# A change to a kernel

A Trainium2 kernel in raw Bass. Each change is traced through the code before it is run; then its result is given, and at the end why.

## The inputs

From the reference program:

~~~python
D_MODEL = 1024
BATCH = 1
SEQ = 256
DEPTH = 2
CHUNK = 64
Q_BLOCK = 128
PLE_DIM = 256
D_FF = 2816
CONV_DIM = 512
CONV_GROUPS = 8
CONV_K = 3
N_HEADS = 8
NOPE_DIM = 128
ROPE_DIM = 64
V_DIM = 128
Q_LORA = 384
KV_LORA = 256
ROPE_THETA = 10000.0
EPS = 1e-6
QK_DIM = NOPE_DIM + ROPE_DIM
ATTN_SCALE = QK_DIM ** -0.5
IN_SPLITS = (CONV_DIM, CONV_DIM, CONV_DIM, Q_LORA, KV_LORA, ROPE_DIM, D_MODEL, D_MODEL)
IN_COLS = sum(IN_SPLITS)
GLA_HEADS = 4
GLA_DK = D_MODEL // 2 // GLA_HEADS
GLA_DV = D_MODEL // GLA_HEADS
GLA_GATE_RANK = 16
GLA_TAU = 16.0
GLA_CHUNK = 64
NSA_HEADS = 16
NSA_GROUPS = 4
NSA_HPG = NSA_HEADS // NSA_GROUPS
NSA_HEAD_DIM = D_MODEL // NSA_HEADS
CMP_BLOCK = 32
CMP_STRIDE = 16
CMP_HIDDEN = 256
SLC_BLOCK = 64
SLC_TOP_N = 16
WINDOW = 512
ROPE_THETA_2 = 500000.0
ROT_DIM = NSA_HEAD_DIM // 4
N_EXPERTS = 16
N_EXPERT_GROUPS = 4
EXPERTS_PER_GROUP = N_EXPERTS // N_EXPERT_GROUPS
TOP_K = 2
D_FF_EXPERT = D_MODEL // 4
DN_ALPHA = (2 * DEPTH) ** 0.25
def setup_inputs(seed=0):
    out = dict(first_inputs(seed))
    for name, value in second_inputs(seed + 1).items():
        if name != "x":
            out[name + "_2"] = value
    return out
def setup_inputs(seed=0):
    import zlib
    import numpy as np
    out = dict(_drawn_inputs(seed))
    spreads = {}
    factors = {'nsa_cmp_pe_2': 2.721}
    for name, (base, spread) in spreads.items():
        noise = np.random.default_rng([zlib.crc32(name.encode()), seed]).standard_normal(out[name].shape)
        drawn = base * np.exp(spread * noise) if base else spread * noise
        out[name] = __import__('jax').numpy.asarray(drawn.astype(out[name].dtype))
    for name, factor in factors.items():
        out[name] = (out[name] * factor).astype(out[name].dtype)
    return out
~~~

## The kernel

This version passes the check below. Parts that the changes do not touch are left out, as marked.

~~~python
import math
from contextlib import ExitStack, contextmanager
import numpy as np
import concourse.bass as bass
from concourse import mybir
F32 = mybir.dt.float32
F32R = mybir.dt.float32r
BF16 = mybir.dt.bfloat16
I32 = mybir.dt.int32
ALU = mybir.AluOpType
ACT = mybir.ActivationFunctionType
AX = mybir.AxisListType
P = 128
T = 256
TT = T // P
D = 1024
KD = D // P
# ... lines 18 to 32 left out
NE, EG = 16, 4
# ... lines 34 to 37 left out
ARENA = 16 * 1024
LINE = 128
SIDE = 256
FF_TRIPS = DFF // SIDE
HB = DFF // P
# ... lines 43 to 46 left out
QUADS = 3
ROWS_OF_QUADS = QUADS * P
# ... lines 49 to 69 left out
def offsets(widths):
    at, out = 0, {}
# ... lines 72 to 115 left out
    seen = end[None, None, :] <= pos[:, :, None]
# ... lines 117 to 124 left out
    more = np.where(g[None, :, None] < g[:, None, None], SLOT * np.arange(1, SPARE + 1)[None, None], 4.0 * T)
# ... lines 126 to 154 left out
        half = ROPE // 2
# ... lines 156 to 182 left out
        for half in range(2):
# ... lines 184 to 205 left out
def small_operands(a):
# ... lines 207 to 232 left out
    put("b_router", np.broadcast_to(a["moe_b_router_2"][None], (P, NE)))
# ... lines 234 to 241 left out
class Seen:
    def __init__(self, who, per_trip):
        self.who, self.per_trip, self.count, self.loops = who, per_trip, {}, []
    def more(self, sem, n=1, tag=""):
        key = sem.name + tag
        self.count[key] = self.count.get(key, 0) + n
        return self.at(sem, tag)
    def at(self, sem, tag=""):
        key = sem.name + tag
        value = self.count.get(key, 0)
        for label, trip in self.loops:
            step = self.per_trip.get((self.who, label, key), 0)
            if step:
                value = trip * step + value
        return value
    @contextmanager
    def loop(self, engine, label, trips):
        before = dict(self.count)
# ... lines 260 to 267 left out
def two_blocks(nc, per_trip, stream, consts, masks, smalls, x_in, p_in, pos_in, out):
    n_units = stream.shape[0]
    with ExitStack() as ctx:
# ... lines 271 to 294 left out
        arena_at = (nc.sbuf_usable_end - 4 * ARENA - LINE) // 512 * 512 + LINE
        arena = nc.alloc_sbuf_tensor_at("arena", [P, ARENA], F32, offset=arena_at)
        y_at = arena_at - 2 * 4 * KD * T
        y_both = nc.alloc_sbuf_tensor_at("y_both", [P, 2, KD, T], F32R, offset=y_at)
# ... lines 299 to 304 stand in the diff
        psa = ctx.enter_context(nc.psum_tensor("psa", [P, 4, 512], F32))
        psd = ctx.enter_context(nc.psum_tensor("psd", [P, 4, 512], F32))
        def psa_of(bank):
            return psa[:, bank, :]
        def psd_of(bank):
            return psd[:, bank, :]
        def view(at, *shape):
            n = math.prod(shape)
            v = arena[:, at:at + n]
            if len(shape) == 1:
                return v
            names = "abcd"[:len(shape)]
            return v.rearrange(f"p ({' '.join(names)}) -> p {' '.join(names)}",
                               **{c: s for c, s in zip(names, shape)})
# ... lines 319 to 375 left out
        r_s, r_b, r_sel, r_tmp = (view(11264 + 32 * i, TT * NE) for i in range(4))
        r_gt, r_ge = view(11392, 128), view(11520, 128)
        r_rank, r_grp, r_win, r_den = view(11648, 32), view(11680, 8), view(11688, 8), view(11696, 2)
        r_slot, r_at = view(11712, 8), view(11720, TT)
        r_group_rank = view(11776, 8)
# ... lines 381 to 386 stand in the diff
        x_flat = [t[:].rearrange("p k t -> p (k t)") for t in (x_hi, x_lo)]
        one_hot = x_flat[0][:, 0:TT * ROWS_OF_QUADS].rearrange("p (a s) -> p a s", a=TT)
        one_hot_f = one_hot.bitcast(F32)
        one_hot_t = x_flat[1][:, 0:QUADS * T].rearrange("p (q t) -> p q t", q=QUADS)
        slots_x = view(0, KD, ROWS_OF_QUADS)
        hid = view(3072, EG, QUADS, 2 * P)
        moe_gate, moe_side = (x32[:].rearrange("p k t -> p (k t)")[:, c:c + QUADS * SIDE].rearrange(
            "p (q c) -> p q c", q=QUADS) for c in (0, QUADS * SIDE))
        token_h, token_l = (t[:].rearrange("p k t -> p (k t)").rearrange("p (a d) -> p a d", a=TT)
# ... lines 396 to 412 stand in the diff
        nsa_rows = view(4096, TT, NHEADS, 32)
        nsa_v = view(6144, 2, TT, NG, DH)
        nsa_k32 = view(9216, 2, 2, T)
# ... lines 416 to 492 left out
        token_out, token_hi = sem("token_out"), sem("token_hi")
        logits_out, tokens_known = sem("logits_out"), sem("tokens_known")
        scores_ready = sem("scores_ready")
        group_won, ranked, slots_known = sem("group_won"), sem("ranked"), sem("slots_known")
        gates_ready, gates_out = sem("gates_ready"), sem("gates_out")
        mix_known = sem("mix_known")
        runs_known = sem("runs_known")
# ... lines 500 to 503 left out
        gathered, slots_act, slots_dve = sem("gathered"), sem("slots_act"), sem("slots_dve")
        one_hot_turned, one_hot_copied = sem("one_hot_turned"), sem("one_hot_copied")
# ... lines 506 to 514 left out
        def scattered(tt, half):
            return scatter_banks[2 * half + tt].rearrange("p (a t) -> p a t", a=2)
# ... lines 517 to 522 left out
        def four(half, acc=psa):
            return acc[:, 2 * half:2 * half + 2, :].rearrange("p a (b t) -> p (a b) t", b=2)
        @block.sync
        def _(sp):
# ... lines 527 to 531 left out
            def fetch(at):
                s = ring[0] % SLOTS
                ring[0] += 1
                for c, landed in zip(UNIT_HALVES, (raw_full[s], raw_rest[s])):
                    sp.wait_ge(lo_done, seen.more(lo_done))
                    sp.dma_start(raw[:, s, c], stream[at, :, c]).then_inc(landed, 16)
            def experts(at, layer):
                units_before = at - MOE_UNITS * layer
                for n in range(SETS):
# ... lines 541 to 547 left out
                    for i in range(2):
                        sp.dma_start(moe_w[:, EG * place + 2 * i:EG * place + 2 * i + 2, :].rearrange("p g c -> p (g c)"),
                                     stream[at + 2 * n + i]).then_inc(set_in[place], 16)
# ... lines 551 to 613 left out
        def _(act):
# ... lines 615 to 617 left out
            def step(ins):
                ins.then_inc(act_step, 1)
                act.wait_ge(act_step, seen.more(act_step))
            def split_hi():
# ... lines 622 to 625 left out
                act.activation(w_hi[:, s, UNIT_HALVES[0]], raw[:, s, UNIT_HALVES[0]], ACT.Copy).then_inc(hi_done, 1)
                act.wait_ge(raw_rest[s], seen.more(raw_rest[s], 16))
                act.activation(w_hi[:, s, UNIT_HALVES[1]], raw[:, s, UNIT_HALVES[1]], ACT.Copy).then_inc(hi_done, 1)
            def split_x(pieces, src, hi, to=0):
                for a, b in pieces:
                    act.wait_ge(x32_ready, seen.more(x32_ready))
                    act.activation(hi[:, to + a:to + b, :], src[:, a:b, :], ACT.Copy).then_inc(xh_ready, 1)
            def operand_piece(j, gains, hi):
                act.wait_ge(norm_in, seen.more(norm_in))
                for k in (2 * j, 2 * j + 1):
                    ins = act.activation(hi[:, k, :], h[:, k, :], ACT.Copy, scale=gains[:, k:k + 1])
# ... lines 637 to 659 left out
            def token_norm(i, z, banks, split=False):
# ... lines 661 to 680 left out
                def high(j):
                    lo, hi = PIECES[j]
                    act.activation(x_hi[:, lo:hi, :], h[:, lo:hi, :], ACT.Copy).then_inc(xh_ready, 1)
# ... lines 684 to 699 left out
            def feed_forward(gains, to):
# ... lines 701 to 703 left out
                for i in range(FF_TRIPS):
                    acc = hidden_banks(i)
                    act.wait_ge(unit_done, seen.more(unit_done, tag="result"))
                    act.activation(act_gate[:], acc[:, 0:2, T:2 * T], ACT.Copy).then_inc(low_copied, 1)
# ... lines 708 to 711 left out
                    act.activation(side[:, 0, :], acc[:, 2, T:2 * T], ACT.Copy).then_inc(low_copied, 1)
                    act.wait_ge(unit_done, seen.more(unit_done, tag="result"))
                    act.activation(side[:, 1, :], acc[:, 3, T:2 * T], ACT.Copy).then_inc(low_copied, 1)
                    split_hi()
                    act.wait_ge(side_ready, seen.more(side_ready))
                    act.activation(hid_both[:, 2 * i:2 * i + 2, 0, :], side[:], ACT.Copy).then_inc(hid_hi, 1)
# ... lines 718 to 726 left out
            def moe(last):
                def tokens_hi(half):
                    for tt in range(TT):
                        act.wait_ge(token_out, seen.more(token_out))
                        act.activation(token_h[:, tt, 512 * half:512 * half + 512], token_banks[2 * half + tt],
                                       ACT.Copy).then_inc(token_hi, 1)
                def silu(i):
# ... lines 734 to 740 left out
                    act.activation(moe_gate[:, q, :], run_banks[e % 2][q][:, 0:SIDE], ACT.Silu).then_inc(moe_silu, 1)
                def hidden_copied(i):
                    act.wait_ge(moe_turned, seen.more(moe_turned))
                    act.activation(hid[:, i // QUADS, i % QUADS, :], turn_banks[i % 4], ACT.Copy).then_inc(moe_hid_copied, 1)
                def out_hi(half):
                    for q in range(QUADS):
# ... lines 747 to 750 left out
                        act.activation(y_h[:, q, 512 * half:512 * half + 512], run_banks[half][q],
                                       ACT.Copy).then_inc(moe_out_hi, 1)
                def copied(n):
                    act.wait_ge(set_in[n % PLACES], seen.more(set_in[n % PLACES], 2 * 16))
                    if n >= 2:
                        act.wait_ge(set_done, before + n - 1)
                    for i in range(2):
                        act.activation(copies[n % 2][:, 2 * i, :],
                                       moe_w[:, bass.ds(groups[i] + EG * (n % PLACES), 1), :].rearrange("p a c -> p (a c)"),
                                       ACT.Copy).then_inc(act_copied, 1)
                before = SETS if last else 0
                act.wait_ge(logits_out, seen.more(logits_out))
                act.activation(r_s, psd[:, 0, 0:TT * NE], ACT.Sigmoid).then_inc(scores_ready, 1)
                tokens_hi(0)
                tokens_hi(1)
                act.preload_act_table(ACT.Silu)
# ... lines 767 to 779 stand in the diff
                    if e < EG and behind == K_SETS - 1:
                        for i in range(QUADS * e, QUADS * e + QUADS):
                            silu(i)
                    if 0 < e <= EG and behind == 0:
# ... lines 784 to 794 left out
            def attention(items, scale, probs, probs_t):
                act.preload_act_table(ACT.Exp)
                for t in range(items + 4):
                    if 0 <= t - 2 < items:
                        act.wait_ge(t_done, seen.more(t_done))
                        act.activation(probs_t[t % 2], psd[:, t % 2, 0:384], ACT.Copy).then_inc(pt_ready, 1)
# ... lines 801 to 808 left out
                    if 0 <= t - 4:
                        i = t - 4
                        act.wait_ge(pv_done, seen.more(pv_done))
                        act.activation(y_hi[:, i, :], psd[:, 2 + i % 2, 0:T], ACT.Copy).then_inc(xh_ready, 1)
# ... lines 813 to 816 left out
            for l in range(DEPTH):
# ... lines 818 to 844 left out
                units(2, lambda j: act.activation(q_n[:, 4 * j:4 * j + 4, :], four(j), ACT.Copy).then_inc(act_evac, 1))
                units(1, lambda j: act.activation(keys_n, psd[:].rearrange("p a (b t) -> p (a b) t", b=2),
                                                  ACT.Copy).then_inc(act_evac, 1))
# ... lines 848 to 853 left out
                act.activation(x_hi[:, 6:8, :], p_all[:, bass.ds(l * 2, 2), :], ACT.Copy).then_inc(act_out, 1)
                feed_forward(gain("ple"), y_hi)
                units(2, lambda j: act.activation(g_mla[:, 4 * j:4 * j + 4, :], four(j), ACT.Copy).then_inc(gate_out, 1))
# ... lines 857 to 913 left out
            for a in range(2):
# ... lines 915 to 919 left out
                act.activation(by_block(y_hi, a)[:, :, 60:62], pe_both, ACT.Copy).then_inc(xh_ready, 1)
# ... lines 921 to 939 left out
            act.activation(nsa_pt, four(1, psd), ACT.Copy).then_inc(pt_copied, 1)
# ... lines 941 to 947 left out
            for t in range(0, items + 6, 2):
# ... lines 949 to 954 left out
                if t >= 8 and t % 4 == 0:
                    i = (t - 8) // 4
                    act.wait_ge(o_summed, seen.more(o_summed))
                    act.activation(y_hi[:, i, :], psd[:, 2 + i % 2, 0:T], ACT.Copy).then_inc(xh_ready, 1)
                if 0 <= t - 2 < items:
                    act.wait_ge(t_done, seen.more(t_done))
                    act.activation(nsa_probs_t[:, (t - 2) % 4], psd[:, 0, 0:384], ACT.Copy).then_inc(pt_ready, 1)
# ... lines 962 to 967 left out
        def _(dve):
# ... lines 969 to 971 left out
            def step(ins):
                ins.then_inc(dve_step, 1)
                dve.wait_ge(dve_step, seen.more(dve_step))
            def mark(signal):
                dve.drain().then_inc(signal, 1)
            def settle():
                dve.drain()
            def split_lo():
                s = ring[0] % SLOTS
                ring[0] += 1
                for c in UNIT_HALVES:
                    dve.wait_ge(hi_done, seen.more(hi_done))
                    dve.tensor_tensor(w_lo[:, s, c], raw[:, s, c], w_hi[:, s, c], ALU.subtract).then_inc(lo_done, 1)
            def split_lo_half(half):
                s, c = ring[0] % SLOTS, UNIT_HALVES[half]
                dve.wait_ge(hi_done, seen.more(hi_done))
                dve.tensor_tensor(w_lo[:, s, c], raw[:, s, c], w_hi[:, s, c], ALU.subtract).then_inc(lo_done, 1)
                ring[0] += half
            def split_x(pieces, src, hi, lo, to=0):
                for a, b in pieces:
                    dve.wait_ge(xh_ready, seen.more(xh_ready))
                    dve.tensor_tensor(lo[:, to + a:to + b, :], src[:, a:b, :], hi[:, to + a:to + b, :],
                                      ALU.subtract).then_inc(x_ready, 1)
# ... lines 995 to 1012 left out
            def token_norm(i, z, banks, chunks, split=False):
# ... lines 1014 to 1020 left out
                for tt in range(TT):
                    dve.tensor_scalar(normal(tt, 0), z(tt, 0), tok_mv[:, tt, 0:1], tok_rstd[:, tt:tt + 1],
                                      ALU.subtract, ALU.mult).then_inc(first_normal, 1)
# ... lines 1024 to 1055 left out
            def feed_forward(gains, to):
# ... lines 1057 to 1059 left out
                for i in range(FF_TRIPS):
# ... lines 1061 to 1076 left out
                    dve.tensor_tensor(hid_both[:, k, 1, :], side[:], hid_both[:, k, 0, :], ALU.subtract).then_inc(hid_ready, 1)
                def output(b):
                    if b < KD - 1:
                        dve.wait_ge(bank_done, seen.more(bank_done))
                    else:
                        dve.wait_ge(unit_done, seen.at(unit_done, "result"))
# ... lines 1083 to 1107 left out
            def attention(items, scale, probs):
                for t in range(items + 5):
                    if 0 <= t - 5:
                        i = t - 5
                        dve.wait_ge(xh_ready, seen.more(xh_ready))
                        dve.tensor_tensor(y_lo[:, i, :], psd[:, 2 + i % 2, 0:T], y_hi[:, i, :],
                                          ALU.subtract).then_inc(o_done, 1)
# ... lines 1115 to 1141 left out
            for l in range(DEPTH):
# ... lines 1143 to 1258 left out
                dve.tensor_tensor(x_lo[:, 6:8, :], p_all[:, bass.ds(l * 2, 2), :], x_hi[:, 6:8, :],
                                  ALU.subtract).then_inc(x_ready, 1)
# ... lines 1261 to 1322 left out
            dve.tensor_tensor(gla_t.rearrange(by_chunk, c=CHUNK),
                              b_c[:, :, CHUNK - 1:CHUNK].broadcast_to([P, n_c, CHUNK]), b_c,
                              ALU.subtract).then_inc(for_act, 1)
# ... lines 1326 to 1343 left out
            settle()
# ... lines 1345 to 1376 left out
            def two_heads_normed(half):
                settle()
# ... lines 1379 to 1398 left out
            def beats(score, n_x, rank):
                def at(t, mine):
                    v = t[:, 0:n_x * EG].rearrange("p (x e) -> p x e", e=EG)
                    v = v.unsqueeze(3) if mine else v.unsqueeze(2)
                    return v.broadcast_to([P, n_x, EG, EG])
                full = slice(0, n_x * EG * EG)
                gt, ge = (t[:, full].rearrange("p (x j i) -> p x j i", j=EG, i=EG) for t in (r_gt, r_ge))
                dve.tensor_tensor(ge, at(score, False), at(score, True), ALU.is_ge)
                step(dve.tensor_tensor(gt, at(score, False), at(score, True), ALU.is_gt))
# ... lines 1408 to 1410 left out
                step(dve.tensor_reduce(rank, r_gt[:, full].rearrange("p (x i) -> p x i", i=EG), AX.X, ALU.add))
            def moe(last):
                by_token = "p (a e) -> p a e"
                x_e = "p (x e) -> p x e"
                def tokens_lo(half):
                    c = slice(512 * half, 512 * half + 512)
                    for tt in range(TT):
                        dve.wait_ge(token_hi, seen.more(token_hi))
                        ins = dve.tensor_tensor(token_l[:, tt, c], token_banks[2 * half + tt],
                                                token_h[:, tt, c].bitcast(F32), ALU.subtract)
                    return ins
                def hidden(i):
# ... lines 1423 to 1426 left out
                    dve.scalar_tensor_tensor(moe_side[:, q, :], moe_gate[:, q, :], slot_gates[:, q, e:e + 1],
                                             run_banks[e % 2][q][:, SIDE:2 * SIDE], ALU.mult, ALU.mult).then_inc(moe_hid, 1)
                def copied(n):
                    dve.wait_ge(set_in[n % PLACES], seen.more(set_in[n % PLACES], 2 * 16))
                    if n >= 2:
                        dve.wait_ge(set_done, (SETS if last else 0) + n - 1)
                    for i in range(2):
                        dve.tensor_copy(copies[n % 2][:, 2 * i + 1, :],
                                        moe_w[:, bass.ds(groups[i] + EG * (n % PLACES), 1), :].rearrange(
                                            "p a c -> p (a c)")).then_inc(dve_copied, 1)
                def out_lo(half):
                    c = slice(512 * half, 512 * half + 512)
                    for q in range(QUADS):
                        dve.wait_ge(moe_out_hi, seen.more(moe_out_hi))
                        dve.tensor_tensor(y_l[:, q, c], run_banks[half][q], y_h[:, q, c].bitcast(F32),
                                          ALU.subtract).then_inc(moe_out_lo, 1)
                def moments(half):
                    for tt in range(TT):
                        dve.wait_ge(z_done, seen.more(z_done))
                        moments_of([(tt, scatter_banks[2 * half + tt])], half)
                dve.wait_ge(scores_ready, seen.more(scores_ready))
                bias = small("b_router").unsqueeze(1).broadcast_to([P, TT, NE])
                step(dve.tensor_tensor(r_b.rearrange(by_token, a=TT), r_s.rearrange(by_token, a=TT), bias, ALU.add))
                beats(r_b, TT * NE // EG, r_rank)
                step(dve.scalar_tensor_tensor(r_tmp, r_rank, 2.0, r_b, ALU.is_lt, ALU.mult))
                step(dve.tensor_reduce(r_grp, r_tmp.rearrange(x_e, e=EG), AX.X, ALU.add))
                beats(r_grp, TT, r_group_rank)
                step(dve.tensor_scalar(r_win, r_group_rank, 1.0, None, ALU.is_lt))
                dve.sem_inc(group_won, 1)
                win = r_win.rearrange(by_token, a=TT)
                step(dve.tensor_tensor(r_place, const("places").rearrange("p (n g) -> p n g", n=2).unsqueeze(2).broadcast_to(
# ... lines 1458 to 1464 stand in the diff
                                  in_group.unsqueeze(1).unsqueeze(3).broadcast_to([P, EG, EG, SPARE]),
                                  const("more").rearrange("p (g f m) -> p g f m", g=EG, f=EG), ALU.is_gt)
                step(dve.tensor_tensor(r_slot, rank, r_win, ALU.mult))
                dve.tensor_reduce(r_spare, r_more, AX.X, ALU.add)
                step(dve.tensor_reduce(r_at, r_slot.rearrange(by_token, a=TT), AX.X, ALU.add))
# ... lines 1470 to 1472 left out
                step(dve.tensor_reduce(r_offset, r_far, AX.X, ALU.add))
                step(dve.scalar_tensor_tensor(r_offset, r_at, float(SLOT), r_offset, ALU.is_ge, ALU.mult))
                step(dve.tensor_tensor(r_at, r_near, r_offset, ALU.add))
                dve.wait_ge(ids_ready, seen.more(ids_ready))
# ... lines 1477 to 1482 stand in the diff
                dve.tensor_copy(run_group, r_group).then_inc(runs_known, 1)
                tokens_lo(1).then_inc(tokens_known, 1)
# ... lines 1485 to 1490 stand in the diff
                step(dve.tensor_tensor(r_sel, r_sel, r_s, ALU.mult))
                step(dve.tensor_reduce(r_den, r_sel.rearrange(by_token, a=TT), AX.X, ALU.add))
# ... lines 1493 to 1503 stand in the diff
                    e, behind = divmod(n - 1, K_SETS)
                    if e < EG and behind == K_SETS - 1:
                        for i in range(QUADS * e, QUADS * e + QUADS):
# ... lines 1507 to 1517 left out
            token_norm(1, scattered, turn_rest, 2, split=True)
# ... lines 1519 to 1531 left out
            def block_low(a):
                dve.wait_ge(xh_ready, seen.more(xh_ready))
                for i0 in (0, 8):
                    lo, hi = (by_block(part, a)[:, i0:i0 + 8, 0:60].rearrange("p i (c g) -> p i c g", g=NG)
                              for part in (y_lo, y_hi))
                    dve.tensor_tensor(lo, block_tokens(a, i0), hi, ALU.subtract)
                dve.tensor_tensor(by_block(y_lo, a)[:, :, 60:62], pe_both, by_block(y_hi, a)[:, :, 60:62],
                                  ALU.subtract).then_inc(x_ready, 1)
# ... lines 1540 to 1615 left out
            step(dve.tensor_reduce(top, rows_s, AX.X, ALU.max))
            dve.tensor_tensor(rows_s, rows_s, top.unsqueeze(2).broadcast_to([P, nrow, 16]),
                              ALU.subtract).then_inc(for_act, 1)
            rope_keys(0, nsa_ks, pair(3))
            dve.wait_ge(act_out, seen.more(act_out))
            step(dve.tensor_reduce(total, rows_p, AX.X, ALU.add))
# ... lines 1622 to 1632 left out
            def nsa_maximum(t):
                dve.wait_ge(s_done, seen.more(s_done))
                dve.tensor_reduce(nsa_top[:, t % 4, 0:1], psa[:, t % 4, 0:P], AX.X, ALU.max, negate=True)
# ... lines 1636 to 1644 left out
            for t in range(0, items + 6, 2):
# ... lines 1646 to 1657 left out
                if t >= 8 and t % 4 == 0:
                    i = (t - 8) // 4
                    dve.wait_ge(xh_ready, seen.more(xh_ready))
                    dve.tensor_tensor(y_lo[:, i, :], psd[:, 2 + i % 2, 0:T], y_hi[:, i, :],
                                      ALU.subtract).then_inc(o_done, 1)
# ... lines 1663 to 1668 left out
        def _(pe):
# ... lines 1670 to 1678 left out
            def settle(leave=0):
                while len(pending) > leave:
                    signal = pending.pop(0)
                    pe.wait_ge(signal, seen.more(signal))
            def product(out, w, x, first, last, weights_move=False):
                (wh, wl), (xh, xl) = w, x
                for n, (a, b) in enumerate(((wh, xh), (wh, xl), (wl, xh))):
                    lhs, rhs = (b, a) if weights_move else (a, b)
                    ins = pe.matmul(out, lhs, rhs, start=first and n == 0, stop=last and n == 2,
                                    skip_group_check=True)
# ... lines 1689 to 1734 left out
            def keep_warm(n, bank):
                for _ in range(n):
                    pe.matmul(bank, zero[:, 0:P], zero[:], start=True, stop=True, skip_group_check=True)
            def residual(out, tt, ks, first=False):
                for n, k in enumerate(ks):
                    pe.matmul(out[:, n * P:n * P + P], h[:, k, tt * P:tt * P + P], ident,
                              start=first and n == 0, stop=False, is_transpose=True, skip_group_check=True)
# ... lines 1742 to 1767 left out
            def feed_forward(operand=x):
                def gate_up(acc, part, waits=()):
                    def high(j, ks):
                        for k in ks:
                            pe.matmul(acc[:, 2 * part + j, :], parts(s, (2 * k + j) * P, (2 * k + j + 1) * P)[0],
                                      operand[2][:, :, k, :], start=k == 0, stop=False, skip_group_check=True)
                    def low(j, ks):
                        for k in ks:
                            ins = pe.matmul(acc[:, 2 * part + j, 0:T], parts(s, (2 * k + j) * P, (2 * k + j + 1) * P)[1],
                                            operand[0][:, k, :], start=False, stop=k == KD - 1, skip_group_check=True)
# ... lines 1778 to 1789 left out
                scaled, made = seen.at(gate_scaled), seen.at(side_ready)
# ... lines 1791 to 1801 left out
                hid_before = seen.at(hid_ready)
                for u in range(FF_TRIPS):
                    s = take()
                    first, after = PER_UNIT * u, PER_UNIT * u + PER_UNIT
                    for b in range(first // HB, (after - 1) // HB + 1):
                        out = output_bank(b)
                        here = range(max(first, b * HB), min(after, b * HB + HB))
                        for place in here:
                            k, at = place - b * HB, place - first
# ... lines 1811 to 1815 left out
                            pe.matmul(out, parts(s, at * P, at * P + P)[0], hid_both[:, k], start=k == 0, stop=False,
                                      skip_group_check=True)
                        for place in here:
                            k, at = place - b * HB, place - first
                            ins = pe.matmul(out[:, 0:T], parts(s, at * P, at * P + P)[1], hid_both[:, k, 0, :],
                                            start=False, stop=k == HB - 1, skip_group_check=True)
# ... lines 1822 to 1828 left out
            def moe():
                tri, w = const("earlier"), small("w_router").rearrange("p (k e) -> p k e", k=KD)
                for j, piece in enumerate(PIECES):
                    ready = (even_normed, odd_normed)[j % 2]
                    pe.wait_ge(ready, seen.more(ready))
                    for k in range(*piece):
                        for tt in range(TT):
                            ins = pe.matmul(psd[:, 0, tt * NE:tt * NE + NE], h[:, k, tt * P:tt * P + P], w[:, k, :],
                                            start=k == 0 and tt == 0, stop=k == KD - 1, skip_group_check=True)
# ... lines 1838 to 1844 left out
                keep_warm(4, psa_of(2))
                pe.wait_ge(group_won, seen.more(group_won))
                n = TT * EG
                pe.matmul(psa[:, 1, 0:n], tri, r_win, start=True, stop=False, skip_group_check=True)
                pe.matmul(psa[:, 1, EG:n], ones, r_win[:, 0:EG], start=False, stop=False, skip_group_check=True)
                for tt in range(TT):
                    ins = pe.matmul(psa[:, 1, n:n + EG], ones, r_win[:, tt * EG:tt * EG + EG], start=False, stop=tt == 1,
                                    skip_group_check=True)
                ins.then_inc(ranked, 1)
# ... lines 1854 to 1871 stand in the diff
                    sets[0] += 1
                    pe.wait_ge(set_in[n % PLACES], seen.more(set_in[n % PLACES], 2 * 16))
                    return n
# ... lines 1875 to 1884 left out
                def by_runs(n, q, out, x_of, first, last):
# ... lines 1886 to 1888 left out
                    for k in range(2):
                        for j in range(4):
                            ins = pe.matmul(out[SLOT * j:SLOT * j + SLOT, :], x_of(k, j), weights_of(n, q, j, k),
                                            start=first and k == 0, stop=last and k == 1, skip_group_check=True)
                    return ins
                def gate_up(e, m, behind=None):
                    n = take_set()
                    if e == 0:
# ... lines 1897 to 1902 stand in the diff
                        if q == QUADS - 1:
                            ins.then_inc(set_done, 1)
                        elif m == K_SETS - 1:
# ... lines 1906 to 1908 left out
                def turn(i):
                    pe.wait_ge(moe_hid, seen.more(moe_hid))
                    if i == 0:
                        pe.wait_ge(one_hot_copied, seen.more(one_hot_copied))
                    if i >= 2:
                        pe.wait_ge(moe_hid_copied, copied + i - 1)
# ... lines 1915 to 1917 left out
                def down(half, e, behind=None):
                    n = take_set()
                    for q in range(QUADS):
                        if half == 0:
                            pe.wait_ge(moe_hid_copied, copied + QUADS * e + q + 1)
                        ins = by_runs(n, q, run_banks[half][q],
# ... lines 1924 to 1931 left out
                def scatter(piece, q):
                    half, tt = piece // 2, piece % 2
                    for y_part in (y_h, y_l):
                        ins = pe.matmul(scatter_banks[piece], one_hot_t[:, q, tt * P:tt * P + P],
                                        y_part[:, q, 512 * half:512 * half + 512],
                                        start=False, stop=q == QUADS - 1 and y_part is y_l, skip_group_check=True)
                    return ins
                copied = seen.at(moe_hid_copied)
                gate_up(0, 0)
                pe.wait_ge(slots_act, seen.at(slots_act) + K_SETS - 1)
                pe.wait_ge(slots_dve, seen.at(slots_dve) + K_SETS - 1)
# ... lines 1943 to 1953 stand in the diff
                ins.then_inc(one_hot_turned, 1)
                for e in range(EG):
                    for m in range(K_SETS):
# ... lines 1957 to 1962 left out
                for e in range(EG):
                    down(1, e)
                    if e == 0:
                        pe.wait_ge(moe_out_lo, seen.more(moe_out_lo, QUADS))
                        for piece in range(4):
                            residual(scatter_banks[piece], piece % 2, range(4 * (piece // 2), 4 * (piece // 2) + 4),
# ... lines 1969 to 1980 left out
            def diagonal(out, mask):
                by_tile = "p (x c) -> p x c"
                pe.matmul(out.rearrange(by_tile, c=P)[:, 0:3:2, :], ident_bf[:],
                          mask_bf[:, mask * 384:mask * 384 + 384].rearrange(by_tile, c=P)[:, 0:3:2, :], start=True,
                          stop=False, skip_group_check=True)
            def attention(items, mask, scores, lhs_v, probs, probs_t, meanwhile):
                def score(t):
                    out = psa[:, (t + 2) % 4, 0:384]
                    diagonal(out, mask)
                    for tt in range(TT):
                        keys = P * (tt + 1)
                        terms = scores(t, tt, keys)
                        for n, (a, b) in enumerate(terms):
                            ins = pe.matmul(out[:, P * tt:P * tt + keys], a, b, start=False,
                                            stop=tt == 1 and n == len(terms) - 1, skip_group_check=True)
# ... lines 1996 to 2001 left out
                def weigh(t):
# ... lines 2003 to 2007 left out
                    pe.matmul(out, v0, probs_t[t % 2][:, 0:T], start=True, stop=False, skip_group_check=True)
                    pe.matmul(out[:, P:T], v1, probs_t[t % 2][:, T:384], start=False, stop=True,
                              skip_group_check=True).then_inc(pv_done, 1)
                for t in range(items + 3):
                    if t < items:
                        score(t)
                    if t == 2:
                        settle()
# ... lines 2016 to 2022 left out
            keep_warm(44, psa_of(2))
            seen.more(norm_in, 4)
            seen.more(sq_ready)
            for l in range(DEPTH):
# ... lines 2027 to 2038 left out
                settle(1)
# ... lines 2040 to 2042 left out
                settle(2)
                columns([block_of(b, psd) for b in range(KD)], 2, y)
                pending.append(act_evac)
                settle(1)
# ... lines 2047 to 2058 left out
                settle(1)
# ... lines 2060 to 2078 left out
                settle()
# ... lines 2080 to 2084 left out
                pe.wait_ge(norm_in, seen.at(norm_in) - 2)
# ... lines 2086 to 2101 left out
            for k in range(KD):
                part = slice(LOW * (k % 4), LOW * (k % 4) + LOW)
                ins = pe.matmul(psd[part, 0, 0:T], w_low[:, k, :], h[:, k, :], start=k < 4, stop=k >= 4,
                                skip_group_check=True)
# ... lines 2106 to 2168 left out
            for i in range(GH):
                for dv in range(2):
                    v0 = i * GDV + dv * P
                    for tt in range(TT):
                        pe.matmul(psa[:, i, dv * T + tt * P:dv * T + tt * P + P], gla_v[:, tt, v0:v0 + P],
                                  gla_scores[:, 2 * i + tt, :], start=dv == 0 and tt == 0, stop=False,
                                  skip_group_check=True)
# ... lines 2176 to 2389 left out
~~~

## The check

Each version is built for the chip and then run in the instruction-level simulator with its race detector on. The run must end, and the outputs must be finite and agree with the reference within bounds. A version can fail by a data race, a semaphore race, a deadlock, NaN or inf, wrong values, a read of memory that it has not written, or a refusal by the build. The simulator fills memory that was never written with NaN and refuses most reads of bytes that still belong to an earlier tile.

## Change 1, to the kernel above

~~~diff
--- before.py
+++ after.py
@@ -299,6 +299,7 @@
         y_hi, y_lo = y_both[:, 0], y_both[:, 1]
         moe_w = nc.alloc_sbuf_tensor_at("moe_w", [P, PLACES * EG, UNIT // 2], F32, offset=raw_at)
         y_parts = nc.alloc_sbuf_tensor_at("y_parts", [P, 2, QUADS, D], F32R, offset=arena_at + 4 * 6144)
+        own_parts = nc.alloc_sbuf_tensor_at("own_parts", [P, TT, 2, EG], F32R, offset=arena_at + 4 * 12008)
         copies = [nc.alloc_sbuf_tensor_at("copies_even", [P, 4, UNIT // 2], F32, offset=arena_at + 4 * 12288),
                   nc.alloc_sbuf_tensor_at("copies_odd", [P, 4, UNIT // 2], F32, offset=y_at)]
         hid_both = nc.alloc_sbuf_tensor_at("hid_both", [P, HB, 2, T], F32R, offset=arena_at)
@@ -381,6 +382,7 @@
         r_more, r_spare = view(11808, EG, EG * SPARE), view(11920, EG)
         r_far, r_offset = view(11924, TT, EG + 1), view(11936, TT)
         r_place, r_near = view(11940, 2, TT, EG), view(11956, TT)
+        r_own = view(12000, TT, EG)
         r_upto_tile, r_group = view(11960, SPARE, EG - 1), view(11984, SPARE)
         run_group = view(11992, SPARE).bitcast(I32)
         slot_gates = view(11744, QUADS, EG)
@@ -396,17 +398,17 @@
                             for t in (y_hi, y_lo))
         y_h, y_l = y_parts[:, 0], y_parts[:, 1]
         token_banks = [psd_of(1), psd_of(2), psd_of(3), psa_of(3)]
-        gather_banks = [psd_of(0), psd_of(1), psa_of(0), psd_of(2), psa_of(2), psd_of(3), psa_of(3), psa_of(1)]
-        run_banks = [[psd_of(0), psd_of(1), psa_of(0)], [psd_of(2), psd_of(3), psa_of(1)]]
+        gather_banks = [psd_of(0), psa_of(0), psa_of(1), psa_of(2), psd_of(1), psd_of(2), psd_of(3), psa_of(3)]
+        run_banks = [[psd_of(0), psa_of(0), psa_of(1)], [psd_of(1), psd_of(2), psd_of(3)]]
         turn_banks = [psa_of(2)[:, 0:T], psa_of(3)[:, 0:T], psa_of(2)[:, T:2 * T], psa_of(3)[:, T:2 * T]]
-        scatter_banks = [psd_of(0), psd_of(1), psa_of(0), psa_of(2)]
+        scatter_banks = [psd_of(0), psa_of(0), psa_of(1), psa_of(2)]
         n_tok = x32[:].rearrange("p k t -> p (k t)").rearrange("p (a d) -> p a d", a=TT)
         parts_bn = stats[:, 0:48].rearrange("p (a j s) -> p a j s", a=TT, s=6)
         tok_mv = stats[:, 48:52].rearrange("p (a s) -> p a s", s=2)
         tok_rstd, tok_shift = stats[:, 52:54], stats[:, 54:56]
         rms_by_token = stats[:, 56:58]
         turn_psd = [psd_of(b) for b in range(4)]
-        turn_rest = [psd_of(2), psd_of(3), psa_of(1), psa_of(3)]
+        turn_rest = [psd_of(1), psd_of(2), psd_of(3), psa_of(3)]
         nsa_q = view(0, KD, T)
         nsa_ks = view(2048, 2, 2, T)
         nsa_kw = view(3072, 2, 2, T)
@@ -767,13 +769,14 @@
                 for k in range(0, KD, 2):
                     act.wait_ge(gathered, seen.more(gathered, 1 if k == 0 else 2))
                     act.activation(slots_x[:, k, :], gather_banks[k][:, 0:ROWS_OF_QUADS], ACT.Copy).then_inc(slots_act, 1)
+                    if k == 0:
+                        act.wait_ge(runs_known, seen.more(runs_known))
+                        groups = [act.value_load(run_group[0:1, d:d + 1], min_val=0, max_val=EG - 1) for d in (3, 5)]
+                        copied(0)
                 act.wait_ge(gathered, seen.more(gathered))
-                act.wait_ge(runs_known, seen.more(runs_known))
-                groups = [act.value_load(run_group[0:1, d:d + 1], min_val=0, max_val=EG - 1) for d in (3, 5)]
-                copied(0)
                 act.wait_ge(one_hot_turned, seen.more(one_hot_turned))
                 act.activation(one_hot_t[:, 0:2, :], psa[:, 3, :].rearrange("p (q t) -> p q t", q=2), ACT.Copy)
-                act.activation(one_hot_t[:, 2, :], psa[:, 1, 0:T], ACT.Copy).then_inc(one_hot_copied, 1)
+                act.activation(one_hot_t[:, 2, :], psa[:, 2, T:2 * T], ACT.Copy).then_inc(one_hot_copied, 1)
                 for n in range(1, SETS):
                     copied(n)
                     e, behind = divmod(n - 1, K_SETS)
@@ -1458,7 +1461,6 @@
                     [P, 2, TT, EG]), win.unsqueeze(1).broadcast_to([P, 2, TT, EG]), ALU.mult))
                 dve.tensor_reduce(r_near, r_place[:, 0], AX.X, ALU.add)
                 step(dve.tensor_reduce(r_far[:, :, EG:EG + 1].rearrange("p a e -> p (a e)"), r_place[:, 1], AX.X, ALU.add))
-                tokens_lo(0)
                 dve.wait_ge(ranked, seen.more(ranked))
                 rank, in_group = psa[:, 1, 0:TT * EG], psa[:, 1, TT * EG:TT * EG + EG]
                 dve.tensor_tensor(r_more.rearrange("p g (f m) -> p g f m", f=EG),
@@ -1477,6 +1479,7 @@
                 for tt in range(TT):
                     ins = dve.tensor_scalar(one_hot[:, tt, :], slot_ids.rearrange("p q s -> p (q s)"), r_at[:, tt:tt + 1], None, ALU.is_equal)
                 ins.then_inc(slots_known, 1)
+                tokens_lo(0).then_inc(tokens_known, 1)
                 step(dve.tensor_tensor(r_upto_tile, const("spare").rearrange("p (d g) -> p d g", g=EG - 1),
                                        r_spare[:, 1:EG].unsqueeze(1).broadcast_to([P, SPARE, EG - 1]), ALU.is_ge))
                 step(dve.tensor_reduce(r_group, r_upto_tile, AX.X, ALU.add))
@@ -1485,6 +1488,9 @@
                 for k in range(1, KD, 2):
                     dve.wait_ge(gathered, seen.more(gathered, 2))
                     dve.tensor_copy(slots_x[:, k, :], gather_banks[k][:, 0:ROWS_OF_QUADS]).then_inc(slots_dve, 1)
+                    if k == 1:
+                        groups = [dve.value_load(run_group[0:1, d:d + 1], min_val=0, max_val=EG - 1) for d in (4, 6)]
+                        copied(0)
                 step(dve.tensor_scalar(r_sel, r_rank, 2.0, None, ALU.is_lt))
                 step(dve.tensor_tensor(r_sel.rearrange(x_e, e=EG), r_sel.rearrange(x_e, e=EG),
                                        r_win.unsqueeze(2).broadcast_to([P, TT * EG, EG]), ALU.mult))
@@ -1493,11 +1499,14 @@
                 step(dve.reciprocal(r_den, r_den))
                 dve.scalar_tensor_tensor(r_tmp.rearrange(by_token, a=TT), r_sel.rearrange(by_token, a=TT), 1.0 / ALPHA,
                                          r_den.unsqueeze(2).broadcast_to([P, TT, NE]), ALU.mult,
-                                         ALU.mult).then_inc(gates_ready, 1)
-                groups = [dve.value_load(run_group[0:1, d:d + 1], min_val=0, max_val=EG - 1) for d in (4, 6)]
-                copied(0)
+                                         ALU.mult)
+                settle()
+                step(dve.tensor_reduce(r_own, r_tmp.rearrange("p (a g e) -> p a e g", a=TT, g=EG), AX.X, ALU.add))
+                step(dve.tensor_copy(own_parts[:, :, 0], r_own))
+                dve.tensor_tensor(own_parts[:, :, 1], r_own, own_parts[:, :, 0].bitcast(F32),
+                                  ALU.subtract).then_inc(gates_ready, 1)
                 dve.wait_ge(gates_out, seen.more(gates_out))
-                step(dve.tensor_reduce(slot_gates, psa[:, 2, 0:QUADS * NE].rearrange("p (q g e) -> p q e g", g=EG, e=EG),
+                step(dve.tensor_reduce(slot_gates, psa[:, 2, 0:QUADS * 2 * EG].rearrange("p (q i e) -> p q e i", i=2, e=EG),
                                        AX.X, ALU.add))
                 for n in range(1, SETS):
                     copied(n)
@@ -1854,18 +1863,25 @@
                 token = (token_h, token_l)
                 keep_warm(6, psa_of(2))
                 pe.wait_ge(slots_known, seen.more(slots_known))
-                for k in range(KD):
-                    if k == KD // 2:
+                def gather(k, i):
+                    for tt in range(TT):
+                        ins = pe.matmul(gather_banks[k][:, 0:ROWS_OF_QUADS], token[i][:, tt, k * P:k * P + P],
+                                        one_hot[:, tt, :], start=tt == 0 and i == 0, stop=tt == 1 and i == 1,
+                                        skip_group_check=True)
+                    return ins
+                for half in range(2):
+                    if half == 0:
+                        for k in range(4):
+                            gather(k, 0)
+                    pe.wait_ge(tokens_known, seen.more(tokens_known))
+                    for k in range(4 * half, 4 * half + 4):
+                        if half == 1:
+                            gather(k, 0)
+                        gather(k, 1).then_inc(gathered, 1)
+                    if half == 0:
                         pe.wait_ge(runs_known, seen.more(runs_known))
                         first_group = [pe.value_load(run_group[0:1, d:d + 1], min_val=0, max_val=EG - 1)
                                        for d in range(QUADS)]
-                        pe.wait_ge(tokens_known, seen.more(tokens_known))
-                    for tt in range(TT):
-                        for i in range(2):
-                            ins = pe.matmul(gather_banks[k][:, 0:ROWS_OF_QUADS], token[i][:, tt, k * P:k * P + P],
-                                            one_hot[:, tt, :], start=tt == 0 and i == 0, stop=tt == 1 and i == 1,
-                                            skip_group_check=True)
-                    ins.then_inc(gathered, 1)
                 sets = [0]
                 def take_set():
                     n = sets[0]
@@ -1897,6 +1913,8 @@
                         pe.wait_ge(slots_act, seen.more(slots_act))
                         pe.wait_ge(slots_dve, seen.more(slots_dve))
                     for q in range(QUADS):
+                        if e == 0 and m == 0 and q == 2:
+                            pe.wait_ge(slots_act, seen.at(slots_act) + 1)
                         ins = by_runs(n, q, run_banks[e % 2][q],
                                       lambda k, j: slots_x[:, 2 * m + k, P * q + SLOT * j:P * q + SLOT * j + SLOT],
                                       m == 0, m == K_SETS - 1)
@@ -1943,11 +1961,11 @@
                 pe.wait_ge(gates_ready, seen.more(gates_ready))
                 for q in range(QUADS):
                     for tt in range(TT):
-                        ins = pe.matmul(psa[:, 2, q * NE:q * NE + NE], one_hot_f[:, tt, q * P:q * P + P],
-                                        r_tmp[:, tt * NE:tt * NE + NE], start=q == 0 and tt == 0, stop=tt == 1,
-                                        skip_group_check=True)
+                        ins = pe.matmul(psa[:, 2, 2 * EG * q:2 * EG * q + 2 * EG], one_hot[:, tt, q * P:q * P + P],
+                                        own_parts[:, tt].rearrange("p i e -> p (i e)"),
+                                        start=q == 0 and tt == 0, stop=tt == 1, skip_group_check=True)
                 ins.then_inc(gates_out, 1)
-                turned_to = [psa[:, 3, 0:T], psa[:, 3, T:2 * T], psa[:, 1, 0:T]]
+                turned_to = [psa[:, 3, 0:T], psa[:, 3, T:2 * T], psa[:, 2, T:2 * T]]
                 for q in range(QUADS):
                     for tt in range(TT):
                         ins = pe.transpose(turned_to[q][:, tt * P:tt * P + P], one_hot_f[:, tt, q * P:q * P + P], ident)
~~~

### Trace

1. The diff, hunk by hunk.
 - `own_parts` is a new F32R tensor at arena word 12008, 2·2·4 = 16 words. `r_own` is view(12000), 8 words.
 - `gather_banks`, `run_banks`, `scatter_banks` and `turn_rest` are permuted over psd 0–3 and psa 0–3.
 - ACT: the `runs_known` wait, the group loads and `copied(0)` move into the k=0 trip. The third one-hot piece is read from `psa[:, 2, T:2*T]` instead of bank 1.
 - DVE: `tokens_lo(0)` moves from before `ranked` to after `slots_known`, and now increments `tokens_known`. `copied(0)` moves to k=1. Gates are folded into `r_own` and `own_parts`.
 - PE: gathers for k=0..3 run a high pass before `tokens_known`, then a low pass. The q==2 trip of `gate_up(0, 0)` gets an extra `slots_act` wait. The gate matmul takes `own_parts` into psa bank 2. The third transpose goes to psa bank 2.

2. Space for the new names. `run_group` starts at 11992, and `r_upto_tile` at 11960 with 3·SPARE words ends by 11984, so SPARE is at most 8 and `run_group` ends by 12000. `r_own` is 12000..12008 and `own_parts` 12008..12024. `copies_even` starts at 12288. `y_parts` (6144..12288) covers both new names. It is filled by `out_hi` and `out_lo` after the down products, long after PE's gate matmul has read `own_parts`. No clash here.

3. Gate arithmetic. `r_tmp` rearranged to `p a e g` and reduced over g gives [P,2,4], matching `r_own`. Only the winning group is nonzero, because `r_sel` is multiplied by `r_win`. High part and remainder are written under `own_parts[:, :, 0]` and `[:, :, 1]`, with `settle()` and `step` between dependent operations. The matmul writes 8 columns per q, at 0, 8 and 16. DVE reads 24 columns as `(q i e)` and sums over i, giving [P,3,4] = `slot_gates`. Both matmul operands are F32R in SBUF. Values and shapes agree.

4. `tokens_known` counts. DVE increments once after `tokens_lo(0)` and once after `tokens_lo(1)`. PE waits at half 0 (1) and half 1 (2). `runs_known` is incremented once per layer, and ACT and PE each wait once. ACT's `gathered` waits are 1, 3, 5, 7, 8; DVE's are 2, 4, 6, 8; PE gives 8. These counts balance.

5. Could the early ACT wait close a cycle? ACT copies k=0 and then waits for `runs_known`, which DVE raises without needing ACT's slot copies. `copied(0)` then needs `set_in[0]`. The sync waits for that place are left out. On the printed lines PE's gathers do not depend on ACT here, so no cycle shows.

6. Bank reuse by the gathers. For k=0..3 the banks are psd0, psa0, psa1, psa2. psd0 held the logits, whose ACT read precedes `scores_ready`. psa1 held the ranks, which DVE reads before the `slots_known` increment. The token banks psd1, psd2, psd3 and psa3 are first overwritten at k=4, after the second `tokens_known`. By then both `tokens_lo` calls have read them, and each waited for `token_hi`. Safe.

7. Who orders PE's first high pass behind `token_h`? `gather(k, 0)` for k=0..3 reads `token[0] = token_h`, columns 0..511, right after `pe.wait_ge(slots_known, ...)`. The writer is ACT: `act.activation(token_h[:, tt, 512 * half:512 * half + 512], ...).then_inc(token_hi, 1)`.
 Before the change DVE ran `tokens_lo(0)`, with its two `dve.wait_ge(token_hi, ...)`, ahead of `slots_known`, so `slots_known` carried that order to PE. The block has left, and its waits with it.
 DVE's remaining waits up to `slots_known` are `scores_ready`, `ranked` and `ids_ready`. `scores_ready` is raised by the sigmoid, before ACT's `tokens_hi(0)`. `ranked` is PE's own and depends on `group_won`. ACT's printed moe lines run from the sigmoid through `tokens_hi` to the k loop without raising `ids_ready`; its producer is not printed. PE's lines between the logits and `keep_warm(4, ...)` are left out, but the printed lines from there to `slots_known` have no `token_hi` wait.
 On the printed lines, ACT's writes of `token_h` and PE's reads have no order between them. The first `tokens_known` wait would give one, but it stands after `gather(k, 0)`.

8. Bank hand-over into `gate_up(0, 0)`. `run_banks[0]` is psd0, psa0, psa1, which are gathers 0, 1 and 2. One `slots_act` covers k=0 and one `slots_dve` covers k=1. The added q==2 wait on a second `slots_act` covers k=2. For e=1, psd1..psd3 (gathers 4, 5, 6) are covered by the waits to +K_SETS-1. These are closed.

9. The new target in psa bank 2. After `ins.then_inc(gates_out, 1)` PE goes directly to the transposes. q=0 and q=1 write bank 3, and q=2 writes `psa[:, 2, T:2*T]`. DVE, after `dve.wait_ge(gates_out, ...)`, reads `psa[:, 2, 0:QUADS * 2 * EG]`. Columns 0..23 and 256..511 are disjoint, but the bank and all partitions are the same.
 Does anything hold PE's q=2 transposes until the reduce ends? The printed lines between the increment and the transposes contain only the `turned_to` list. Previously the third piece went to bank 1, apart from the gates in bank 2.
 The Trainium skill's PSUM page states that a TensorE write with a VectorE read in one bank and quadrant raises PSUM_COLLISION even at disjoint columns, and must be guarded by bank.

10. The same bank has a second pair. ACT's read of `psa[:, 2, T:2*T]` waits only for `one_hot_turned`, and DVE's gate reduce waits only for `gates_out`. The skill's PSUM page counts read against read as a collision too. Nothing printed separates them.

11. `copied(0)` writes `copies_even` at 12288 and up, outside `slots_x`, the gates and the tokens. `copied(1)` overwrites `y_both`, but on both engines it follows the eighth `gathered`. No further fault.

12. Weighing. Both faults are of one class. The `token_h` read before any `token_hi` order is met first in program order, though hidden lines could still order it. The bank-2 conflict between PE's third transpose and DVE's gate reduce rests almost wholly on printed lines. Counts, space and values otherwise hold, so the forecast is a data race.

Verdict before the run: it fails with a data race (chance of passing: 6 in 100).

### Result

The version failed with a data race.

~~~text
RaceCondition: Single-core race (core 0)
READ(y_both_50) without proper synchronization with prior op WRITE(y_both_50) which is Activation instruction #925, but this READ is only synchronized with Activation instructions through #924.
Prior Instruction I-2475 : ACT Activation wait:S[token_out]>=1 out=[dt.float32r@y_both_50_set:[[4096, 128], [1, 512]]] in=[dt.float32@psd_set+512:[[2048, 128], [1, 512]], 0, 1, 0] func=ActivationFunctionType.Copy  update:S[token_hi]++1
Current Instruction I-16376 :  PE Matmult wait:S[slots_known]>=1 out=[dt.float32@psd_set:[[2048, 128], [1, 384]]] in=[dt.float32r@x_both_set:[[4096, 128], [1, 384]], dt.float32r@y_both_50_set:[[4096, 128], [1, 128]]] start_tensor_calc=True stop_tensor_calc=False tile_size=(128, 128) tile_position=(0, 0) 
  Fi
~~~

## Trying a fix

Step 7 found this fault. ACT #925 is the `tokens_hi(0)` write of `token_h`, which the message calls `y_both_50`. PE I-16376 is `gather(0, 0)`, synchronized with ACT only through #924. The cut-off tail adds nothing needed. Steps 9 and 10 and DVE's early `run_group` load are mended too.

~~~diff
--- before.py
+++ after.py
@@ -1477,4 +1477,5 @@
                 step(dve.tensor_tensor(r_at, r_near, r_offset, ALU.add))
                 dve.wait_ge(ids_ready, seen.more(ids_ready))
+                dve.wait_ge(token_hi, seen.at(token_hi) + TT)
                 for tt in range(TT):
                     ins = dve.tensor_scalar(one_hot[:, tt, :], slot_ids.rearrange("p q s -> p (q s)"), r_at[:, tt:tt + 1], None, ALU.is_equal)
@@ -1490,4 +1491,5 @@
                     dve.tensor_copy(slots_x[:, k, :], gather_banks[k][:, 0:ROWS_OF_QUADS]).then_inc(slots_dve, 1)
                     if k == 1:
+                        dve.wait_ge(runs_known, seen.more(runs_known))
                         groups = [dve.value_load(run_group[0:1, d:d + 1], min_val=0, max_val=EG - 1) for d in (4, 6)]
                         copied(0)
@@ -1509,4 +1511,5 @@
                 step(dve.tensor_reduce(slot_gates, psa[:, 2, 0:QUADS * 2 * EG].rearrange("p (q i e) -> p q e i", i=2, e=EG),
                                        AX.X, ALU.add))
+                dve.sem_inc(gates_ready, 1)
                 for n in range(1, SETS):
                     copied(n)
@@ -1968,4 +1971,6 @@
                 turned_to = [psa[:, 3, 0:T], psa[:, 3, T:2 * T], psa[:, 2, T:2 * T]]
                 for q in range(QUADS):
+                    if q == QUADS - 1:
+                        pe.wait_ge(gates_ready, seen.more(gates_ready))
                     for tt in range(TT):
                         ins = pe.transpose(turned_to[q][:, tt * P:tt * P + P], one_hot_f[:, tt, q * P:q * P + P], ident)
~~~

DVE again waits for both first-half `token_hi` increments before `slots_known`, which carries that order to PE. The second `gates_ready` increment follows DVE's reduce, so the third transpose and ACT's read of bank 2 come after it. DVE waits for its own `runs_known` before loading groups. Each wait's producer comes earlier, so no cycle shows. The risks are a left-out user of `gates_ready` and a memory clash from the earlier `copied(0)`; a pass is likelier than not. Chance of passing: 77 in 100.

The patched version passed the check.

The run confirms that the reported race is gone and that the new waits deadlock nothing. It tests neither the `run_group` wait nor the bank-2 wait alone, and the patched version was not run on a chip. The patch cures the fault. It gives up two overlaps: DVE's one-hot compares wait again for ACT's first-half copies, and PE's last transposes and ACT's following copies wait for the gate reduce.

## Why change 1 failed

Engines are ordered only through semaphores, as the Trainium skill's architecture page states. Before the change the two `token_hi` waits inside `tokens_lo(0)` stood ahead of the `slots_known` increment, so PE's gathers inherited the order behind ACT's copies. A wait on DVE ahead of that increment restores it; one on PE ahead of its first `gather(k, 0)` would also do. A chip could read stale `token_h`, so the harm is real, though not run.

The trace in hindsight. The forecast was right, by the reported cause; step 7 decided it. Step 11, "No further fault", is false: at k == 1 DVE's `value_load` of `run_group` follows `dve.tensor_copy(run_group, r_group).then_inc(runs_known, 1)` with no completion wait on that copy between. The `gathered` count of 2 needs only the first `tokens_known`, whose increment is issued before that copy. Formerly `step` waits and later `gathered` counts stood between; the patched version waits for `runs_known`. Step 12's "Both faults" therefore undercounts: there are three places. The bank-2 fault of steps 9 and 10 was not reported by any run; the patched version keeps the bank and orders both pairs by a second `gates_ready` increment. Step 7 left hidden PE lines and the `ids_ready` producer open; the message settles that neither gave the order. Step 5 rested on unprinted sync lines, and the passing run shows no deadlock there.

To carry over. When a block is moved past a semaphore increment, list the waits inside it and check each consumer that inherited their order through that increment; do the same for a register load moved closer to the write it reads.
